# A change to a kernel

A Trainium2 kernel in raw Bass for eight cores. Each change is traced through the code before it is run; then its result is given, and at the end why.

## The inputs

From the reference program:

~~~python
D_MODEL = 2048
BATCH = 4
SEQ = 2048
DEPTH = 1
DEC_BATCH = 128
DEC_SEQ = 1
PAST_LEN = 16384
D_MIX = D_MODEL
D_GDN = D_MIX // 2
D_POOL = D_MIX - D_GDN
GDN_HEAD_DIM = 128
GDN_HEADS = D_GDN // GDN_HEAD_DIM
D_QKV = 3 * D_GDN
CONV_W = 4
CHUNK = 64
POOL_WINDOWS = (2, 4, 8, 16)
POOL_GROUPS = len(POOL_WINDOWS)
POOL_GROUP_DIM = D_POOL // POOL_GROUPS
POOL_BUF = max(POOL_WINDOWS) - 1
D_FF = 4 * D_MODEL
N_IN = D_QKV + D_GDN + 2 * GDN_HEADS + D_POOL
EPS = 1e-6
def setup_inputs(seed: int = 0) -> dict:
    key = jax.random.key(seed)
    ks = jax.random.split(key, 20)
    f32 = jnp.float32
    nrm = lambda k, shape, scale: jax.random.normal(k, shape, f32) * scale
    gain = lambda k, n: 1.0 + 0.05 * jax.random.normal(k, (DEPTH, n), f32)
    return {
        "x_prompt": nrm(ks[0], (BATCH, SEQ, D_MODEL), 1.0),
        "x_sample": nrm(ks[1], (DEC_BATCH, DEC_SEQ, D_MODEL), 1.0),
        "state_gdn": nrm(ks[2], (DEPTH, DEC_BATCH, GDN_HEADS, GDN_HEAD_DIM, GDN_HEAD_DIM), 0.1),
        "state_conv": nrm(ks[3], (DEPTH, DEC_BATCH, CONV_W - 1, D_QKV), 1.0),
        "state_pool": nrm(ks[4], (DEPTH, DEC_BATCH, POOL_BUF, D_POOL), 1.0),
        "norm_pre_mix": gain(ks[5], D_MODEL),
        "w_in": nrm(ks[6], (DEPTH, D_MODEL, N_IN), D_MODEL ** -0.5),
        "conv_w": nrm(ks[7], (DEPTH, CONV_W, D_QKV), CONV_W ** -0.5),
        "a_log": jnp.log(jax.random.uniform(ks[8], (DEPTH, GDN_HEADS), f32, 1.0, 16.0)),
        "dt_bias": nrm(ks[9], (DEPTH, GDN_HEADS), 0.1),
        "norm_gdn_out": gain(ks[10], GDN_HEAD_DIM),
        "w_pool": nrm(ks[11], (DEPTH, POOL_GROUPS, POOL_GROUP_DIM, POOL_GROUP_DIM), POOL_GROUP_DIM ** -0.5),
        "pool_scale": 1.0 + 0.1 * jax.random.normal(ks[12], (DEPTH, D_POOL), f32),
        "w_out": nrm(ks[13], (DEPTH, D_MIX, D_MODEL), D_MIX ** -0.5),
        "norm_post_mix": gain(ks[14], D_MODEL),
        "norm_pre_mlp": gain(ks[15], D_MODEL),
        "w_up": nrm(ks[16], (DEPTH, D_MODEL, D_FF), D_MODEL ** -0.5),
        "w_down": nrm(ks[17], (DEPTH, D_FF, D_MODEL), D_FF ** -0.5),
        "norm_post_mlp": gain(ks[18], D_MODEL),
    }
~~~

## The kernel

This version passes the check below. Parts that the changes do not touch are left out, as marked.

~~~python
from contextlib import ExitStack
import numpy as np
import concourse.bass as bass
import concourse.mybir as mybir
from concourse.bass_utils import run_bass_kernel_spmd
F32 = mybir.dt.float32
BF16 = mybir.dt.bfloat16
AF = mybir.ActivationFunctionType
ALU = mybir.AluOpType
D = 2048
NIN = 5136
TP = 1024
# ... lines 13 to 19 left out
UB = ((0, 347), (347, 347), (694, 346))
# ... lines 21 to 34 left out
KQVN = {"q": 0, "k": 1, "v": 2}
# ... lines 36 to 39 left out
DV_A = ["A"] + ["Z%d" % l for l in LEV] + ["kd"]
DV_B = ["A"] + ["Z%d" % l for l in LEV] + ["kd", "intra"]
# ... lines 42 to 67 left out
SV = ([x + str(h) + str(q) for h in H2 for x, q4 in (("x", 3), ("a", 5)) for q in range(q4)]
      + ["z%d%d%d" % (a, q, x) for a in H2 for q in H2 for x in H2]
      + ["m0", "m1", "sil", "sq", "nrm", "qs", "gd0", "gd1", "eb", "qk", "qkc", "kq0", "kq1", "ks", "dl0", "dl1", "dl2", "os0", "qk2", "os1", "osq",
         "rso", "os2", "os3", "mix", "dt0", "dt1"] + ["p%d%d" % (g, x) for g in range(4) for x in H2] + ["ke0", "ke1"])
SA = ["e0", "e1", "e2", "l0", "l1", "b0", "b1", "eg", "r0", "r1"] + ["pl%d" % k for k in range(8)]
SP = (["x%d%d" % (h, q) for h in H2 for q in range(3)] + ["z%d%d" % (a, q) for a in H2 for q in H2] + ["sq", "gd", "qk"]
      + ["S%d" % t for t in range(TS)] + ["os", "t0", "t1", "pl"])
sv_ = lambda name: SV.index(name) + 1
# ... lines 76 to 79 left out
class Plan:
    def __init__(self):
        self.items, self.units, self.banks = [], [], []
        self.last = {}
        self.rot = {}
        self.n = dict(cv=0, v=0, kk=0, raw=0, u=0, pp=0, tr=0)
        self.acc_user = {}
    def take(self, ph, sem, cnt):
        prev = self.last.get(ph)
        self.last[ph] = (sem, cnt)
        return prev
    def unit(self, kind, c0):
        self.units.append(dict(kind=kind, c0=c0, end=None))
        return len(self.units) - 1
    def wbank(self, u, low, high, sem, cnt, **kw):
        k = self.rot.get((low, high), 0)
        self.rot[(low, high)] = k + 1
        ph = low + k % (high - low)
        b = dict(idx=len(self.banks), unit=u, ph=ph, prev=self.take(ph, sem, cnt), **kw)
        self.banks.append(b)
        if u is not None:
            self.units[u]["end"] = b["idx"] + 1
        return b
    def proj(self, kind, h, part, bi, u, j):
        t0, n = BLK[bi]
        s = dict(kind=kind, h=h, part=part, bi=bi, t0=t0, n=n, unit=u, j=j, smp=16 if (part == 1 and bi == 2) else 0,
                 halo=0 if kind == "gate" else (16 if kind == "u" else 4), first=(h % 4 == 0 and bi == 0))
        c = self.n
        if kind in KQVN:
# ... lines 109 to 111 left out
            s["acc_free"] = self.acc_user.get(s["cv"] % 4)
# ... lines 113 to 119 left out
        elif kind == "gate":
# ... lines 121 to 127 left out
        if s["smp"] and kind != "gate":
            c["raw"] += 1
        s["bank"], s["done"] = len(self.banks), done
        self.banks.append(dict(idx=s["bank"], unit=u))
        self.units[u]["end"] = s["bank"] + 1
        return s
    def assign(self):
        k, odd = 0, 0
        for x in self.items:
            if x[0] == "nt":
                g = 2 * x[1] + x[2]
                if x[1] < 8:
                    x[3].append((3 + g % 4, ("x_hT", g - 3) if g >= 4 else None))
                else:
                    x[3].append((6, ("x_hT", g) if g > 16 else ("ab_dv", 6)))
            elif x[0] == "pq" and x[2] == 0:
# ... lines 144 to 150 left out
            elif x[0] == "pp":
                x[1]["prev"] = self.take(2, "pp_ac", x[1]["k"] + 1)
    def blocks(self, lst):
        out, todo = [], {}
        for b, spec in enumerate(lst + [None] * 5):
            if spec is not None:
                (kind, h, part, bi, u, j, new, done) = spec
                s = self.proj(kind, h, part, bi, u, j)
                s["new"] = new
                steps = {}
                if kind in KQVN:
                    steps = {"pc1": (1, 0), "pc2": (1, 1), "pc3": (1, 2), "ps0": (1, 3), "ps1": (2, 0), "ps2": (2, 1), "pm": (2, 2)}
                elif kind == "gate":
                    steps = {"ps0": (1, 0), "ps1": (1, 1), "ps2": (1, 2), "pm": (1, 2)}
                if kind == "k":
                    steps.update(pn0=(2, 3), pn1=(3, 1), pn2=(3, 2), pn3=(3, 3), pn4=(4, 0))
                for x, (db, q) in steps.items():
                    todo.setdefault((b + db, q), []).append((x, s))
            for qi in range(4):
                if spec is not None:
                    out.append(("pq", s, qi))
                out += todo.pop((b, qi), [])
            if spec is not None:
                if done:
                    out.append(("w", u))
                if kind == "u" and j == 1:
                    for dch in H2:
                        todo.setdefault((b + 1, 1 + 2 * dch), []).append(("pp", dict(g=h // 2, bi=bi, k=c2(self, "pp", 1), u=s["u"], dch=dch)))
                out.append(("slot", b))
        return out
    def units_of(self, kind, part, hs, c0, order="block"):
        us = [self.unit("w_in", c0 + h * 128) for h in hs[::2]]
        seq = [(ui, j, bi) for ui in range(len(us)) for j in H2 for bi in range(3)]
        if order == "block":
            seq = [(ui, j, bi) for bi in range(3) for ui in range(len(us)) for j in H2]
        if kind == "u":
            seq = [(ui, j, bi) for ui in range(len(us)) for bi in range(3) for j in H2]
        out = []
        for i, (ui, j, bi) in enumerate(seq):
            out.append((kind, hs[2 * ui + j], part, bi, us[ui], j, all(x[0] != ui for x in seq[:i]), all(x[0] != ui for x in seq[i + 1:])))
        return out
    def chunk(self, n):
        main = n >= 16
        lane = 3 + n % 2
        bank = lambda sem, cnt: (lane, self.take(lane, sem, cnt))
        gd, ga = "gd%d" % (n % 2), "ga%d" % (n % 2)
        n1 = [("gK", n) + bank(gd, V_(n, "A")), ("gI", n) + bank(ga, A_(n, "IL"))]
        n2 = []
        for l in LEV:
            (n1 if l < 3 else n2).append(("gW", n) + bank(ga, A_(n, "W%d" % l)) + (l,))
            (n1 if l < 3 else n2).append(("gZ", n) + bank(gd, V_(n, "Z%d" % l)) + (l,))
        n2 += [("gk", n), ("gD", n) + bank(gd, V_(n, "kd"))]
        if main:
            n2.append(("gQ", n) + bank(gd, V_(n, "intra")))
        if n + 2 < 32:
            n2.append(("gf", n + 2))
        return n1, n2
    def chain(self, n):
        main = n >= 16
        bank = lambda sem, cnt: (5, self.take(5, sem, cnt))
        c = [("gX", n) + bank("ca", CA_(n, "X")), ("gy", n) + bank("ca", CA_(n, "y")), ("gS", n) + bank("cd", CD_(n, "S"))]
        if main:
            c.append(("go", n, 6, self.take(6, "cd", CD_(n, "Fin"))))
        c.append(("gB", n))
        if main:
            c += [("gR", n) + bank("ca", CA_(n, "Ln")), ("gF", n)]
        return c
def c2(pl, k, n):
# ... lines 219 to 224 stand in the diff
    pos, acc = [0] * len(lists), [0.0] * len(lists)
    while any(pos[k] < len(l) for k, l in enumerate(lists)):
        k = min((k for k, l in enumerate(lists) if pos[k] < len(l)), key=lambda k: acc[k] / tot[k])
        x = lists[k][pos[k]]
        out.append(x)
# ... lines 230 to 247 stand in the diff
        out, b = [], 0
        for x in items:
            if lo <= b < hi:
                out.append(x)
            if x[0] == "slot":
                b += 1
        return out
    def pre(t, last):
        return ntile(t) + ([("x", t + 2), ("na", t + 2)] if t + 2 < last else [])
    second = {}
    W_Q, W_K, W_V, W_G, W_U = 0, 1024, 2048, 3072, 4112
    G0, G1 = [0, 1, 2, 3], [4, 5, 6, 7]
    it += [("x", 0), ("x", 1), ("na", 0), ("na", 1), ("w", None)]
    allb = pl.blocks(pl.units_of("k", 0, G0, W_K)
                     + pl.units_of("v", 0, G0, W_V) + pl.units_of("k", 0, G1, W_K) + pl.units_of("v", 0, G1, W_V)
                     + pl.units_of("k", 1, G0, W_K) + pl.units_of("v", 1, G0, W_V) + pl.units_of("q", 1, G0, W_Q)
                     + pl.units_of("gate", 1, G0, W_G) + pl.units_of("k", 1, G1, W_K) + pl.units_of("v", 1, G1, W_V) + pl.units_of("q", 1, G1, W_Q)
                     + pl.units_of("gate", 1, G1, W_G) + pl.units_of("u", 1, list(range(8)), W_U))
    for t in range(3):
        it += pre(t, 8)
    it += weave(slots(allb, 0, 4), pre(3, 8) + pre(4, 8) + pre(5, 8))
# ... lines 269 to 297 stand in the diff
    for ph in range(8):
        pl.last[ph] = None
    wo = [pl.unit("w_out", (x // 2, x % 2)) for x in range(3)]
    for p, n4 in [(p, n4) for n4 in range(4) for p in H2] + [(p, n4) for p in range(2, 9) for n4 in range(4)]:
        t = MID[p]
        b = pl.wbank(wo[min(2 * n4 + 1, 2)] if n4 < 2 else None, 2, 8, "o_ev", len(out) + 1)
        if n4 == 0:
            pl.units[wo[0]]["end"] = b["idx"] + 1
        out.append(dict(bank=b["idx"], n4=n4, t=t, p=p, i=len(out)))
        if t == 8 and n4 == 3:
            for q in range(4):
                comb.append(dict(bank=pl.wbank(None, 2, 8, "z_cb", len(comb) + 1)["idx"], q=q))
    def comb4(low):
        for q in range(4):
            comb.append(dict(bank=pl.wbank(None, low, 8, "z_cb", len(comb) + 1)["idx"], q=q))
    for G in range(8):
        us = [pl.unit("w_up", G * 1024 + k * 256) for k in range(4)]
        order = [(k, c0, n, j) for k in range(4) for j in H2 for c0, n in UB]
        if G == 0:
            order = [(k, c0, n, j) for c0, n in UB for k in H2 for j in H2] + order[12:]
        seen = set()
        for k, c0, n, j in order:
            b = pl.wbank(us[k], 2 if G == 0 and k < 2 and c0 < 694 else 0, 8, "f_re", len(up) + 1)
            up.append(dict(bank=b["idx"], i=len(up), unit=us[k], G=G, fc=k * 2 + j, j=j, c0=c0, n=n, new=k not in seen))
            seen.add(k)
        if G < 7:
            for n4 in range(4):
                w = pl.unit("w_down", (G, n4))
                for i in range(9):
                    b = pl.wbank(w, 0, 8, "f_dn", len(down) + 1)
                    down.append(dict(bank=b["idx"], i=len(down), unit=w, G=G, n4=n4, t=i, new=(i == 0)))
        else:
            for i in (8, 0, 1, 2, 3, 4, 5, 6, 7):
                for n4 in (2, 3, 0, 1):
                    b = pl.wbank(None, 0, 8, "f_dn", len(down) + 1)
                    down.append(dict(bank=b["idx"], i=len(down), unit=None, G=G, n4=n4, t=i, new=False))
                if i == 0:
                    comb4(0)
    return pl, out, up, down, comb
def build_program():
# ... lines 338 to 365 left out
    NV, NK, NCV, NPP, NUB = PL.n["v"], PL.n["kk"], PL.n["cv"], PL.n["pp"], PL.n["u"]
    with ExitStack() as st:
        sb = lambda n, s, d: st.enter_context(nc.sbuf_tensor(n, s, d))
        SEM = {}
        def sem(n):
            SEM[n] = st.enter_context(nc.semaphore(n))
            return SEM[n]
        pb = [st.enter_context(nc.psum_tensor("pb%d" % i, [128, 512], F32)) for i in range(8)]
# ... lines 374 to 420 left out
        for lane in H2:
            Ep.append(a1f(512))
            o = off[0]
            Em.append(a1f(512))
            IL.append(arena1b[:, 2 * o:2 * o + 512])
            Wb.append(arena1b[:, 2 * o + 512:2 * o + 1024])
            for lst in (Eb, DTB, DTBs, At, kg, qg, kd, intra):
                lst.append(a1b(512))
        Xb, yb, osq, qsq = (a1b(512) for _ in range(4))
        rsw, rg = a1f(512), a1f(512)
        acc = [a1f(400) for _ in range(4)]
# ... lines 432 to 434 left out
        assert off[0] <= 25152, off[0]
        uraw, uA, uB = [acc[0], acc[1]], rs, rk
        uw = [[acc[2 + k].bitcast(BF16)[:, x * 400:(x + 1) * 400] for x in H2] for k in H2]
# ... lines 438 to 457 left out
        assert o <= 6144, o
# ... lines 459 to 471 left out
        nrm = arena1[:, 18688:20736]
# ... lines 473 to 490 left out
        gp, ga, gd, gq, ge, fa, fo, gk = ([sem(x + "0"), sem(x + "1")] for x in ("gp", "ga", "gd", "gq", "ge", "fa", "fo", "gk"))
        cp, ca, cd, co, wp_d = sem("cp"), sem("ca"), sem("cd"), sem("co"), sem("wp_d")
        t_pe, t_dv, t_tl, t_out = sem("t_pe"), sem("t_dv"), sem("t_tl"), sem("t_out")
        s_p, s_v, s_a, dl_d = sem("s_p"), sem("s_v"), sem("s_a"), sem("dl_d")
# ... lines 495 to 512 left out
        V_END = sv_("ke1")
# ... lines 514 to 519 left out
        W_OUT0 = [i for i, u in enumerate(UNITS) if u["kind"] == "w_out"][0]
        def wo_tile(x):
            return wbuf[(W_OUT0 + x) % NW] if x < 3 else wox[x - 3]
        def w_tile(s):
            if s["unit"] is not None:
# ... lines 525 to 528 left out
        for it in ITEMS:
            if it[0] == "pq" and it[2] == 3:
                s = it[1]
                key = (s["kind"], s["part"], s["h"] // 4, s["bi"])
                if s["kind"] == "k":
                    DONE[key] = s["kk"] + 1
                elif "v" in s:
                    DONE[key] = s["v"] + 1
                else:
                    ud += 2 + s["h"] // 2 + (2 if s["bi"] == 0 else 0)
# ... lines 539 to 544 left out
        block = st.enter_context(nc.Block())
        @block.tensor
        def _(e):
            def free(prev):
                if prev is not None:
                    e.wait_ge(SEM[prev[0]], prev[1])
            def quarter(s, qi):
# ... lines 552 to 557 left out
                c0 = HC + s["t0"] - s["halo"]
                n = s["n"] + s["halo"] + s["smp"]
# ... lines 560 to 635 left out
            for it in ITEMS:
                k = it[0]
                if k == "pq":
                    quarter(it[1], it[2])
                elif k == "nt":
                    ntile(it[1], it[2], it[3][0])
                elif k == "pn1":
# ... lines 643 to 647 left out
                elif k == "ab1":
# ... lines 649 to 660 left out
                elif k == "ab2":
                    part = it[1]
                    e.wait_ge(ab_ac, 12 if part else 4)
                    e.wait_ge(ab_dv, 11 if part else 2)
                    e.matmul(out=pb[6][:, 0:64], lhsT=utri[:], rhs=gw[:], start=True, stop=True)
                    e.matmul(out=pb[6][:, 64:128], lhsT=onesf[:], rhs=gw[:], start=True, stop=True).then_inc(ab_mm, 1)
                elif k == "ab3":
                    part = it[1]
                    e.wait_ge(ab_dv, 14 if part else 5)
                    e.wait_ge(ab_ac, 14 if part else 6)
                    e.transpose(out=pb[6][0:64, 0:128], in_=gcs[:], identity=identf[:]).then_inc(ab_mm, 1)
                elif k == "pp":
                    s = it[1]
                    t0, n = BLK[s["bi"]]
                    e.wait_ge(u_dv, U_END[s["u"]])
                    e.wait_ge(u_dv, U_END[s["u"] - 1])
                    if s["k"] == 0:
                        e.wait_ge(wp_d, 16)
                    free(s["prev"])
                    for x in H2:
                        ins = e.matmul(out=pb[2][:, 0:n], lhsT=wpl[:, s["g"], x, s["dch"] * 128:(s["dch"] + 1) * 128],
                                       rhs=uw[(s["u"] // 2) % 2][x][:, 0:n], start=(x == 0), stop=(x == 1))
                    ins.then_inc(pp_mm, 1)
                elif k == "sx":
                    h, q = it[1], it[2]
# ... lines 686 to 693 stand in the diff
                    ins.then_inc(s_p, 1)
                elif k == "sz":
                    a, q = it[1], it[2]
                    e.wait_ge(st_d[a], 32)
                    e.wait_ge(s_v, sv_("z%d%d1" % ((2 * a + q - 1) // 2, (2 * a + q - 1) % 2)) if a + q else sv_("x12"))
                    for x in range(4):
                        ins = e.transpose(out=pb[6][:, x * 120:(x + 1) * 120], in_=spc[a][:, (q * 4 + x) * 128:(q * 4 + x + 1) * 128],
                                          identity=identf[0:120, 0:120])
                    ins.then_inc(s_p, 1)
                elif k == "sF":
                    e.wait_ge(s_v, sv_("sq"))
                    free(bank7)
                    e.matmul(out=pb[7][:, 256:512], lhsT=onesb[:], rhs=sqs[:, :, :].rearrange("p c t -> p (c t)"), start=True, stop=True).then_inc(s_p, 1)
                elif k == "sH":
                    e.wait_ge(s_v, sv_("gd1"))
                    e.wait_ge(s_a, sa_("l0"))
                    e.matmul(out=pb[7][:, 256:512], lhsT=onesf[0:16, :], rhs=gd_[:, :, :, :].rearrange("t a h u -> t (a h u)"), start=True,
                             stop=True).then_inc(s_p, 1)
                elif k == "sJ":
                    e.wait_ge(s_v, sv_("qk"))
                    e.wait_ge(s_a, sa_("eg"))
                    e.matmul(out=pb[7][:, 256:384], lhsT=onesf[:], rhs=qk[:, :, :].rearrange("p h t -> p (h t)"), start=True, stop=True).then_inc(s_p, 1)
                elif k == "sS":
                    t = it[1]
                    e.wait_ge(s_v, sv_("kq1"))
# ... lines 719 to 722 left out
                elif k == "sL":
                    e.wait_ge(s_v, sv_("osq"))
                    e.matmul(out=pb[7][:, 256:384], lhsT=onesb[:], rhs=sqs[:, 0:8, :].rearrange("p h t -> p (h t)"), start=True, stop=True).then_inc(s_p, 1)
                elif k == "sO":
                    e.wait_ge(s_v, sv_("dt0") if it[1] else sv_("mix"))
# ... lines 728 to 730 left out
                elif k == "sP":
                    e.wait_ge(s_v, sv_("p31"))
# ... lines 733 to 737 left out
                elif k[0] == "g" and k not in ("gf", "gk", "gB", "gF"):
# ... lines 739 to 743 left out
                    if k == "gK":
# ... lines 745 to 748 left out
                    elif k == "gD":
                        free(prev)
                        heads(lambda h, s: e.transpose(out=pbh[ph][:, s], in_=KT[g][:, h, t0:t0 + 128], identity=identb[:])).then_inc(gp[l], 1)
                    elif k == "gI":
                        e.wait_ge(gd[l], V_(n, "A"))
# ... lines 754 to 758 left out
                    elif k == "gQ":
# ... lines 760 to 763 left out
                    elif k == "gW":
# ... lines 765 to 772 left out
                    elif k == "gZ":
# ... lines 774 to 776 left out
                    elif k == "gX":
                        e.wait_ge(gk[l], OG_(n, "kg"))
# ... lines 779 to 788 left out
                    elif k == "gy":
# ... lines 790 to 793 left out
                    elif k == "go":
                        e.wait_ge(ca, CA_(n, "y"))
                        e.wait_ge(gd[l], V_(n, "intra"))
                        e.wait_ge(gk[l], OG_(n, "qg"))
# ... lines 798 to 802 left out
                    elif k == "gS":
# ... lines 804 to 807 left out
                    elif k == "gR":
# ... lines 809 to 876 left out
        def _(e):
            def conv(s, jj):
                ps = pb[BANKS[s["bank"]]["ph"]]
                ch, a = KQVN[s["kind"]] * 8 + s["h"], acc[s["cv"] % 4][:, 0:s["n"]]
# ... lines 881 to 884 left out
                cw = pvec[:, PV_CONV + ch * 4 + jj:PV_CONV + ch * 4 + jj + 1]
                e.scalar_tensor_tensor(out=a, in0=ps[:, 1 + jj:1 + jj + s["n"]], scalar=cw, in1=a, op0=ALU.mult, op1=ALU.add).then_inc(p_tp, 1)
            def silu(s):
# ... lines 888 to 890 left out
                if s["kind"] == "gate":
                    n += s["smp"]
                    if s["first"] and s["h"] == 0:
# ... lines 894 to 897 left out
                a = acc[s["cv"] % 4][:, 0:n]
# ... lines 899 to 902 left out
                if s["first"] and s["part"]:
# ... lines 904 to 906 left out
            def knorm(s):
                kk, g = s["kk"], s["h"] // 4
                e.wait_ge(n_ln, 2 * kk + 2)
                if s["first"] and s["part"]:
                    for l in H2:
                        e.wait_ge(gp[l], P_(8 * g + 6 + l, "D"))
                e.tensor_tensor(out=KT[g][:, s["h"] % 4, s["t0"]:s["t0"] + s["n"]], in0=acc[s["cv"] % 4][:, 0:s["n"]], in1=rk[kk % 2][:, 0:s["n"]],
                                op=ALU.mult).then_inc(n_kh, 1)
            def pool_in(s):
# ... lines 916 to 920 left out
                while q < win:
# ... lines 922 to 933 left out
                if s["bi"] == 0:
# ... lines 935 to 943 left out
            def post(i, z, fv, xres):
# ... lines 945 to 947 left out
                e.scalar_tensor_tensor(out=fv[0:r, :], in0=fv[0:r, :], scalar=rs_, in1=nrm[0:r, :], op0=ALU.mult, op1=ALU.mult).then_inc(z_st, 1)
# ... lines 949 to 954 left out
            def merge(c, dst):
                e.wait_ge(mm, c["bank"] + 1)
                e.tensor_copy(out=dst[0:16, c["q"] * 512:(c["q"] + 1) * 512], in_=pb[BANKS[c["bank"]]["ph"]][0:16, 0:512]).then_inc(z_cb, 1)
# ... lines 958 to 969 left out
            for it in ITEMS:
                k = it[0]
                if k == "pq" and it[2] == 3:
# ... lines 973 to 976 left out
                elif k == "pm":
                    silu(it[1])
                elif k == "pn4":
                    knorm(it[1])
                elif k == "na":
# ... lines 982 to 985 left out
                elif k == "nt":
# ... lines 987 to 992 left out
                elif k == "hc":
# ... lines 994 to 996 left out
                elif k == "ab1":
# ... lines 998 to 1014 left out
                elif k == "ab2":
# ... lines 1016 to 1023 left out
                elif k == "ab3":
# ... lines 1025 to 1030 left out
                elif k == "sx":
                    h, q = it[1], it[2]
                    e.wait_ge(s_p, sp_("x%d%d" % (h, q)))
                    if h:
                        e.wait_ge(s_v, sv_("a04"))
                    c0 = ((3 * h + q) % 2) * 256
                    e.tensor_copy(out=stT[:, q * 4:q * 4 + 4, :], in_=pb[6][:, c0:c0 + 192].rearrange("p (k t) -> p k t", k=4)).then_inc(s_v, 1)
                elif k == "sy":
                    h = it[1]
                    stv = stT.rearrange("p c (t j) -> p c t j", j=3)
                    hc = slice(12 * h, 12 * h + 12)
                    e.wait_ge(s_v, sv_("x%d2" % h))
                    for jj in range(3):
                        cw = cwv[:, hc, jj:jj + 1].to_broadcast([128, 12, 16])
                        if jj == 0:
                            e.tensor_tensor(out=spre[:, hc, :], in0=stv[:, :, :, 0], in1=cw, op=ALU.mult).then_inc(s_v, 1)
                        else:
                            e.wait_ge(s_v, sv_("a%d%d" % (h, 2 * jj - 2)))
                            e.tensor_tensor(out=sttmp, in0=stv[:, :, :, jj], in1=cw, op=ALU.mult).then_inc(s_v, 1)
                            e.wait_ge(s_v, sv_("a%d%d" % (h, 2 * jj - 1)))
                            e.tensor_tensor(out=spre[:, hc, :], in0=spre[:, hc, :], in1=sttmp, op=ALU.add).then_inc(s_v, 1)
                elif k == "sz":
# ... lines 1053 to 1059 left out
                elif k == "sA":
                    e.wait_ge(cp, CP_(23, "S"))
                    e.tensor_tensor(out=smp, in0=rawtail[:, 0:24, 16:32], in1=cwv[:, :, 3:4].to_broadcast([128, 24, 16]), op=ALU.mult).then_inc(s_v, 1)
                    e.wait_ge(s_v, sv_("m0"))
                    e.tensor_tensor(out=smp, in0=smp, in1=spre[:], op=ALU.add).then_inc(s_v, 1)
                elif k == "sE":
                    e.wait_ge(s_a, sa_("e2"))
                    e.tensor_tensor(out=smp, in0=smp, in1=stmp, op=ALU.mult).then_inc(s_v, 1)
                    e.wait_ge(s_v, sv_("sil"))
                    e.tensor_tensor(out=sqs, in0=smp[:, 0:16, :], in1=smp[:, 0:16, :], op=ALU.mult).then_inc(s_v, 1)
                elif k == "sG":
                    e.wait_ge(s_a, sa_("l1"))
                    e.tensor_tensor(out=smp[:, 0:16, :], in0=smp[:, 0:16, :], in1=stmp[:, 0:16, :], op=ALU.mult).then_inc(s_v, 1)
                    e.wait_ge(s_v, sv_("nrm"))
                    e.tensor_scalar_mul(out=smp[:, 0:8, :], in0=smp[:, 0:8, :], scalar1=128.0 ** -0.5).then_inc(s_v, 1)
                elif k == "sH":
# ... lines 1076 to 1079 left out
                elif k == "sI":
                    e.wait_ge(s_a, sa_("eg"))
                    e.tensor_copy(out=egb[:, 1, :, :].rearrange("p h t -> p (h t)"), in_=pb[7][:, 384:512]).then_inc(s_v, 1)
                elif k == "sJ":
                    e.wait_ge(s_v, sv_("qs"))
                    e.tensor_tensor(out=qk, in0=smp[:, 0:8, :], in1=smp[:, 8:16, :], op=ALU.mult).then_inc(s_v, 1)
                elif k == "sK":
# ... lines 1087 to 1090 left out
                elif k == "sL":
# ... lines 1092 to 1094 left out
                    e.wait_ge(s_v, sv_("ks"))
                    e.tensor_tensor(out=dl, in0=ksq[:, :, :, 0], in1=egb[:, 0, :, :], op=ALU.mult).then_inc(s_v, 1)
                    e.wait_ge(s_v, sv_("dl0"))
                    e.tensor_tensor(out=dl, in0=smp[:, 16:24, :], in1=dl, op=ALU.subtract).then_inc(s_v, 1)
                    e.wait_ge(s_v, sv_("dl1"))
                    e.tensor_tensor(out=dl, in0=dl, in1=egb[:, 1, :, :], op=ALU.mult).then_inc(s_v, 1)
                    e.tensor_tensor(out=osT, in0=ksq[:, :, :, 1], in1=egb[:, 0, :, :], op=ALU.mult).then_inc(s_v, 1)
                    e.wait_ge(s_v, sv_("os0"))
                    e.tensor_tensor(out=qk, in0=qk, in1=dl, op=ALU.mult).then_inc(s_v, 1)
                    e.wait_ge(s_v, sv_("qk2"))
                    e.tensor_tensor(out=osT, in0=osT, in1=qk, op=ALU.add).then_inc(s_v, 1)
                    e.wait_ge(s_v, sv_("os1"))
                    e.tensor_tensor(out=sqs[:, 0:8, :], in0=osT, in1=osT, op=ALU.mult).then_inc(s_v, 1)
                elif k == "sM":
# ... lines 1109 to 1111 left out
                elif k == "sN":
                    e.wait_ge(s_a, sa_("r1"))
                    e.tensor_tensor(out=osT, in0=osT, in1=rso, op=ALU.mult).then_inc(s_v, 1)
                    e.wait_ge(s_v, sv_("os2"))
                    e.tensor_scalar_mul(out=osT, in0=osT, scalar1=pvec[:, PV_GDNOUT:PV_GDNOUT + 1]).then_inc(s_v, 1)
                    e.wait_ge(s_v, sv_("os3"))
                    e.wait_ge(p_mul, DONE["gate", 1, 1, 2])
                    e.tensor_tensor(out=mixT[:, 0:8, TP:NM], in0=osT, in1=mixT[:, 0:8, TP:NM], op=ALU.mult).then_inc(s_v, 1)
                elif k == "sO":
                    e.wait_ge(s_p, sp_("t%d" % it[1]))
                    e.tensor_copy(out=dtm[:, it[1] * 512:(it[1] + 1) * 512], in_=pb[7][0:16, :]).then_inc(s_v, 1)
                elif k == "sP":
                    e.wait_ge(p_raw, PL.n["raw"])
                    for g in range(4):
# ... lines 1126 to 1128 left out
                        e.wait_ge(s_v, sv_("p%d0" % g))
# ... lines 1130 to 1135 left out
                elif k[0] == "g" and k not in ("gf", "gk", "gB"):
                    n = it[1]
                    part, g, c, l = where(n)
                    main = part == 1
                    t0, w0 = c * 128, ws(n)
                    ps = h4(pb[it[2]][:, :]) if len(it) > 2 else None
                    if k == "gK":
                        e.wait_ge(gp[l], P_(n, "K"))
                        if main:
# ... lines 1145 to 1149 left out
                        e.tensor_tensor(out=h4(At[l]), in0=ps, in1=h4((DTBs if main else DTB)[l]), op=ALU.mult).then_inc(gd[l], 1)
                    elif k == "gD":
# ... lines 1152 to 1154 left out
                        e.wait_ge(ab_ac, 14 if main else 6)
                        e.tensor_tensor(out=h4(kd[l]), in0=h4(pbh[it[2]][:, 0:512]), in1=bch(kde[part][:, w0:w0 + 4]), op=ALU.mult).then_inc(gd[l], 1)
                    elif k == "gQ":
# ... lines 1158 to 1160 left out
                    elif k == "gZ":
# ... lines 1162 to 1165 left out
                    elif k == "gS":
# ... lines 1167 to 1175 left out
                    elif k == "gF":
# ... lines 1177 to 1216 left out
            for p in range(9):
                if MID[p] == 8:
                    for c in COMB[0:4]:
                        merge(c, ffr[p % 3])
# ... lines 1221 to 1248 left out
                        e.tensor_copy(out=dv, in_=pb[BANKS[s["bank"]]["ph"]][:, 0:512]).then_inc(f_dn, 1)
# ... lines 1250 to 1252 left out
                        e.tensor_tensor(out=dv, in0=dv, in1=pb[BANKS[s["bank"]]["ph"]][:, 0:512], op=ALU.add).then_inc(f_dn, 1)
# ... lines 1254 to 1263 left out
        def _(e):
            def tap0(s):
                ps = pb[BANKS[s["bank"]]["ph"]]
                ch = KQVN[s["kind"]] * 8 + s["h"]
                e.wait_ge(mm, s["bank"] + 1)
                if s["smp"]:
                    e.activation(out=rawtail[:, ch, :], in_=ps[:, 4 + 240:4 + 272], func=AF.Copy).then_inc(p_raw, 1)
                if s["acc_free"]:
                    e.wait_ge(SEM[s["acc_free"][0]], s["acc_free"][1])
                e.activation(out=acc[s["cv"] % 4][:, 0:s["n"]], in_=ps[:, 1:1 + s["n"]], func=AF.Copy,
                             scale=pvec[:, PV_CONV + ch * 4:PV_CONV + ch * 4 + 1]).then_inc(p_t0, 1)
# ... lines 1275 to 1293 left out
            def ksquare(s):
# ... lines 1295 to 1298 left out
                e.activation(out=sq[kk % 2][:, 0:n], in_=acc[s["cv"] % 4][:, 0:n], func=AF.Square).then_inc(n_sq, 1)
# ... lines 1300 to 1311 left out
            for it in ITEMS:
# ... lines 1313 to 1380 left out
                elif k == "gf":
# ... lines 1382 to 1384 left out
                    if n >= 2:
                        e.wait_ge(gk[l], OG_(n - 2, "qg", "kg"))
# ... lines 1387 to 1389 left out
                    if n >= 2:
                        e.wait_ge(gd[l], V_(n - 2, "intra", "A"))
# ... lines 1392 to 1395 left out
                elif k == "sB":
                    e.wait_ge(s_v, sv_("m1"))
# ... lines 1398 to 1418 left out
                elif k == "sM":
                    e.wait_ge(s_v, sv_("rso"))
# ... lines 1421 to 1423 left out
                elif k == "sP":
                    e.wait_ge(s_p, sp_("pl"))
# ... lines 1426 to 1464 left out
            def square_in(i, z, src, junk):
# ... lines 1466 to 1468 left out
                st = zst[0:r, z % 2:z % 2 + 1]
                if z:
                    e.wait_ge(z_ss, z)
                e.activation(out=junk[0:r, :], in_=src[0:r, :], func=AF.Square, accum_out=st).then_inc(z_rs, 1)
                e.wait_ge(z_rs, 2 * z + 1)
                e.activation(out=st, in_=st, func=AF.Ln, scale=1.0 / D, bias=epst[0:r, 0:1]).then_inc(z_rs, 1)
                e.wait_ge(z_rs, 2 * z + 2)
                e.activation(out=st, in_=st, func=AF.Exp, scale=-0.5).then_inc(z_ss, 1)
# ... lines 1477 to 1525 left out
        def _(e):
            def aff(t, pattern, cm, op, fill, k):
                e.wait_ge(c_pool, k)
                e.affine_select(out=t[:], in_=t[:], pattern=pattern, compare_op=op, fill=fill, base=0, channel_multiplier=cm).then_inc(c_pool, 1)
# ... lines 1530 to 1535 left out
            def w_load(i):
                u = UNITS[i]
                if i >= NW:
                    e.wait_ge(mm, UNITS[i - NW]["end"])
# ... lines 1540 to 1562 left out
            for it in ITEMS:
# ... lines 1564 to 1578 left out
                elif k == "wx":
                    e.wait_ge(mm, UNITS[N1 - 1]["end"])
                    for x in range(3, 7):
                        w_out_in(x // 2, x % 2, wox[x - 3], w_x[x - 3])
                elif k == "gf":
# ... lines 1584 to 1589 left out
                    if part:
                        e.wait_ge(fa[l], FA_(n, "DTB"))
                        if n >= 18:
                            e.wait_ge(gd[l], V_(n - 2, "A"))
                        e.tensor_tensor(out=h4(DTBs[l]), in0=h4(DTB[l]), in1=bc4(ustr[:]), op=ALU.mult).then_inc(fo[l], 1)
                elif k == "gk":
                    n = it[1]
                    part, g, c, l = where(n)
                    main, t0 = part == 1, c * 128
# ... lines 1599 to 1601 left out
                    e.tensor_tensor(out=h4(kg[l]), in0=KT[g][:, :, t0:t0 + 128], in1=h4(Eb[l]), op=ALU.mult).then_inc(gk[l], 1)
                    if main:
# ... lines 1604 to 1606 left out
                        e.tensor_tensor(out=h4(qg[l]), in0=QT[g][:, :, t0:t0 + 128], in1=h4(Eb[l]), op=ALU.mult).then_inc(gk[l], 1)
                elif k == "gK":
                    n = it[1]
                    part, g, c, l = where(n)
                    e.wait_ge(gd[l], V_(n, "A"))
# ... lines 1612 to 1614 left out
                elif k == "gR":
# ... lines 1616 to 1618 left out
                    e.wait_ge(p_mul, done("gate", n))
# ... lines 1620 to 1632 left out
            for n4 in H2:
                e.wait_ge(mm, UNITS[NU - NW + n4]["end"])
                w_down_in(7, n4, wbuf[(NU + n4) % NW], w_l[1 + n4])
        @block.sync
        def _(e):
            for it in ITEMS:
# ... lines 1639 to 1659 left out
                elif k == "sT":
                    t = it[1]
                    if t < 2:
                        for l in H2:
                            e.wait_ge(gp[l], P_(22 + l, "Q"))
                            e.wait_ge(gk[l], OG_(22 + l, "qg"))
# ... lines 1666 to 1668 left out
                elif k == "sO" and it[1] == 1:
                    e.wait_ge(s_v, sv_("dt1"))
# ... lines 1671 to 1688 left out
            e.dma_start(out=nrm, in_=nrm_post.ap()[0]).then_inc(z_n[0], 16)
# ... lines 1690 to 1709 left out
            e.dma_start(out=nrm, in_=nrm_post.ap()[1]).then_inc(z_n[1], 16)
# ... lines 1711 to 1745 left out
def _prep(inputs):
# ... lines 1747 to 1759 left out
    for c in range(8):
# ... lines 1761 to 1769 left out
        for g in range(4):
            pos = s * TP + np.arange(16)
            rows[RB_INVC + g * 16:RB_INVC + (g + 1) * 16] = 1.0 / np.minimum(pos + 1, 2 << g)
        m = dict(shared)
        m.update(xall=xall, rows_bc=np.broadcast_to(rows, (128, RB)).copy(),
                 st_gdn=f("state_gdn")[0, c * TS:(c + 1) * TS], st_conv=f("state_conv")[0, c * TS:(c + 1) * TS].reshape(TS * 3, 3072),
                 st_pool=f("state_pool")[0, c * TS:(c + 1) * TS].reshape(TS * 15, 1024))
# ... lines 1777 to 1779 left out
def kernel(**inputs):
# ... lines 1781 to 1788 left out
    pp = np.zeros((1, 4, 15, 1024), np.float32)
# ... lines 1790 to 1805 left out
~~~

## The check

Each version is built for the chip and then run in the instruction-level simulator with its race detector on. The run must end, and the outputs must be finite and agree with the reference within bounds. A version can fail by a data race, a semaphore race, a deadlock, NaN or inf, wrong values, a read of memory that it has not written, or a refusal by the build. The simulator fills memory that was never written with NaN and refuses most reads of bytes that still belong to an earlier tile.

## Change 1, to the kernel above

~~~diff
--- before.py
+++ after.py
@@ -219,6 +219,16 @@
     pl.n[k] += n
     return pl.n[k] - n
 COST = dict(pq=0.75, nt=1.25, sS=2.5, sF=0.5, sO=1.5, sx=0.5, sz=0.6, ab1=8.0, pn1=0.2, pp=0.8, gK=0.4, gD=0.4, gI=0.8, gQ=0.4, gW=0.4, gZ=0.4, gX=0.8, gy=0.4, gS=0.4, go=0.8, gR=0.5)
+STEP = dict(nt=(0.3, "V", 1.1), na=(0, "A", 2.5, "V", 1.1), hc=(0, "V", 0.3), ab1=(1.5, "V", 0.4, "A", 1.5), ab2=(0.5, "V", 0.8, "A", 0.5), ab3=(0.3, "V", 0.3),
+            pc1=(0, "V", 0.57), pc2=(0, "V", 0.57), pc3=(0, "V", 0.57), ps0=(0, "A", 0.5), ps1=(0, "A", 0.5), ps2=(0, "A", 0.5), pm=(0, "V", 0.65),
+            pn0=(0, "A", 0.5), pn1=(0.3,), pn2=(0, "A", 0.53), pn3=(0, "A", 0.5), pn4=(0, "V", 0.55), pp=(0.4, "A", 0.6),
+            gf=(0, "A", 0.6, "P", 1.25, "A", 1.6, "P", 1.25), gK=(0.32, "V", 0.7, "P", 1.2), gI=(0.65, "A", 0.6), gW=(0.32, "A", 0.6), gZ=(0.32, "V", 0.7),
+            gk=(0, "P", 2.4), gD=(0.32, "V", 0.7), gQ=(0.32, "V", 0.7), gX=(0.65, "A", 0.6), gy=(0.32, "A", 0.6), gS=(0.32, "V", 1.4), go=(0.65, "A", 1.2),
+            gB=(0, "A", 0.6), gR=(0.7, "A", 1.2, "P", 1.2), gF=(0, "V", 0.7), sx=(0.6, "V", 0.4), sy=(0, "V", 1.5), sz=(0.6, "V", 0.8), sS=(1.8,),
+            sA=(0, "V", 0.8), sB=(0, "A", 0.5), sC=(0, "A", 0.5), sD=(0, "A", 0.5), sE=(0, "V", 0.8), sF=(0.5, "A", 0.8), sG=(0, "A", 0.5, "V", 0.6),
+            sH=(0.5, "V", 0.6), sI=(0, "A", 0.3, "V", 0.3), sJ=(0.3, "V", 0.3), sK=(0, "V", 0.7), sL=(0.3, "V", 2.2), sM=(0, "V", 0.3, "A", 0.6),
+            sN=(0, "V", 0.8), sO=(0.8, "V", 0.6))
+HOP = 0.1
 def weave(*lists):
     out = []
     tot = [max(sum(COST.get(x[0], 0.0) for x in l), 0.1) for l in lists]
@@ -230,18 +240,165 @@
         pos[k] += 1
         acc[k] += COST.get(x[0], 0.0)
     return out
+class Order:
+    def __init__(self, last):
+        self.t = dict(T=0.0, A=0.0, V=0.0, P=0.0)
+        self.end = {}
+        self.last = last
+        self.users = []
+    def key(self, x):
+        k = x[0]
+        if k == "pq":
+            return ("pq", x[1]["bank"], x[2])
+        if k[0] == "p":
+            return (k, x[1]["k"] if k == "pp" else x[1]["bank"])
+        if k in ("gW", "gZ"):
+            return (k, x[1], x[4])
+        if k == "nt":
+            return (k, x[1], x[2])
+        return x[:2] if k[0] == "g" else tuple(x)
+    def needs(self, x):
+        k = x[0]
+        if k == "pq":
+            if x[2] == 0 and len(self.users) >= 3:
+                return [self.users[-3]]
+            return []
+        if k[0] == "p" and k != "pp":
+            s = x[1]
+            b = s["bank"]
+            gate = s["kind"] == "gate"
+            before = dict(pc1=("pq", b, 3), pc2=("pc1", b), pc3=("pc2", b), ps0=("pq", b, 3) if gate else ("pc3", b), ps1=("ps0", b), ps2=("ps1", b),
+                          pm=("ps2", b), pn0=("pm", b), pn1=("pn0", b), pn2=("pn1", b), pn3=("pn2", b), pn4=("pn3", b)) if k in STEP else {}
+            r = [before[k]] if k in before else []
+            if s["first"] and s["part"]:
+                g = s["h"] // 4
+                if k == "pm" and s["kind"] in ("v", "q"):
+                    r.append(("gB", 8 * g + 7))
+                if k == "pn4":
+                    r += [("gD", 8 * g + 6), ("gD", 8 * g + 7)]
+            return r
+        if k == "na":
+            return [("sz", 1, 1)] if x[1] >= 8 else []
+        if k == "nt":
+            return [("na", x[1])]
+        if k == "wp":
+            return [("gF", 23)]
+        if k == "sA":
+            return [("gF", 23), ("gf", 25)]
+        if k == "sx":
+            return [("s0",)] + ([("sx", (3 * x[1] + x[2] - 1) // 3, (x[2] - 1) % 3)] if x[1] + x[2] else [])
+        if k == "sz":
+            return [("s1",)] if x[1] + x[2] == 0 else [("sz", (2 * x[1] + x[2] - 1) // 2, (2 * x[1] + x[2] - 1) % 2)]
+        if k == "sS":
+            return [("sT", x[1])]
+        if k[0] != "g":
+            return []
+        n = x[1]
+        p, g, bi = n // 16, (n // 8) % 2, (n % 8) // 3
+        blk = lambda kind, step: (step, self.last[kind, p, g, bi])
+        main = n >= 16
+        r = []
+        if k == "gf":
+            r = [("ab3", p)] + ([("gZ", n - 2, 5)] if n >= 2 else [])
+        elif k == "gK":
+            r = [blk("k", "pn4"), ("gf", n)] + ([("gQ" if n >= 18 else "gD", n - 2)] if n >= 2 else []) + ([("gB", n - 3)] if n >= 3 else [])
+            if n >= 19:
+                r.append(("gF", n - 3))
+        elif k == "gI":
+            r = [("gK", n)]
+        elif k == "gW":
+            r = [("gI", n)] if x[4] == 0 else [("gZ", n, x[4] - 1)]
+        elif k == "gZ":
+            r = [("gW", n, x[4])]
+        elif k == "gk":
+            r = [("gf", n)] + ([("gF" if n >= 18 else "gB", n - 2)] if n >= 2 else []) + ([blk("q", "pm")] if main else [])
+        elif k == "gD":
+            r = [("gF" if n >= 18 else "gB", n - 2)] if n >= 2 else []
+        elif k == "gQ":
+            r = [blk("q", "pm")]
+        elif k == "gX":
+            r = [("gk", n), blk("v", "pm")] + ([("gB", n - 1)] if n else []) + ([("gF", n - 1)] if n >= 17 else [])
+        elif k == "gy":
+            r = [("gX", n), ("gZ", n, 5)]
+        elif k == "gS":
+            r = [("gy", n), ("gD", n)]
+        elif k == "go":
+            r = [("gy", n), ("gQ", n)]
+        elif k == "gB":
+            r = [("gS", n)]
+        elif k == "gR":
+            r = [("go", n), blk("gate", "pm")]
+        elif k == "gF":
+            r = [("gR", n)]
+        return r
+    def ready(self, x):
+        r = self.needs(x)
+        if any(y not in self.end for y in r):
+            return None
+        st = self.steps(x)
+        t = max([self.end[y] + HOP for y in r], default=0.0)
+        if x[0] in ("s0", "s1", "sT", "x") or not (st[0] or len(st) > 1):
+            return 0.0
+        return max(0.0, t - self.t["T"]) if st[0] else max(0.0, t - max(self.t["T"], self.t[st[1]]))
+    def steps(self, x):
+        if x[0] != "pq":
+            return STEP.get(x[0], (0,))
+        s = x[1]
+        pe = 0.61 * (s["n"] + s["halo"]) / 388
+        if x[2] < 3 or s["kind"] == "gate":
+            return (pe,)
+        if s["kind"] == "u":
+            return (pe, "A", 0.55, "V", 0.67 * (2 + s["h"] // 2))
+        return (pe, "A", 0.54)
+    def put(self, x):
+        st = self.steps(x)
+        t = max([self.end[y] + HOP for y in self.needs(x)], default=0.0)
+        if st[0]:
+            t = self.t["T"] = max(self.t["T"], t) + st[0]
+        for eng, us in zip(st[1::2], st[2::2]):
+            t = self.t[eng] = max(self.t[eng], t + HOP) + us
+        self.end[self.key(x)] = t + {"x": 7.0, "s0": 20.0, "s1": 12.0, "sT": 6.0}.get(x[0], 0.0) + (self.t["T"] if x[0] in ("x", "s0", "s1", "sT") else 0.0)
+        if x[0] == "pq" and x[2] == 0:
+            s = x[1]
+            self.users.append({"gate": ("pm", s["bank"]), "u": ("pq", s["bank"], 3)}.get(s["kind"], ("pc3", s["bank"])))
+    def merge(self, lists, share):
+        out = []
+        tot = [max(sum(self.steps(x)[0] for x in l), 0.1) for l in lists]
+        pos, acc, base = [0] * len(lists), [0.0] * len(lists), [None] * len(lists)
+        for l in lists:
+            assert len(l)
+        while any(pos[k] < len(l) for k, l in enumerate(lists)):
+            left = [k for k, l in enumerate(lists) if pos[k] < len(l)]
+            wait = {k: self.ready(lists[k][pos[k]]) for k in left}
+            open_ = [k for k in left if wait[k] is not None]
+            assert open_, [lists[k][pos[k]][:2] for k in left]
+            far = lambda k: base[k] + (share[k] - base[k]) * acc[k] / tot[k]
+            for k in open_:
+                if base[k] is None:
+                    base[k] = max(0.0, min([far(y) for y in left if base[y] is not None], default=0.0)) if out else 0.0
+            k = min(open_, key=lambda k: (wait[k] if wait[k] > 0.15 else 0.0, far(k)))
+            x = lists[k][pos[k]]
+            self.put(x)
+            out.append(x)
+            pos[k] += 1
+            acc[k] += self.steps(x)[0]
+        return out
 def tables():
     pl = Plan()
     it = pl.items
     def ntile(t):
         return [("nt", t, half, []) for half in H2]
-    def gdn(p0):
-        out = []
+    def streams(p0):
+        lanes, ch = [[], []], []
         for n in range(8 * p0, 8 * p0 + (8 if p0 < 3 else 10)):
+            if n - 1 in second:
+                lanes[(n - 1) % 2] += second.pop(n - 1)
             if n < 32:
                 first, second[n] = pl.chunk(n)
-            out += weave(first if n < 32 else [], second.pop(n - 1, []), pl.chain(n - 2) if n >= 2 else [])
-        return out
+                lanes[n % 2] += first
+            if n >= 2:
+                ch += pl.chain(n - 2)
+        return lanes[0], lanes[1], ch
     def abs_(part):
         return [("ab1", part), ("ab2", part), ("ab3", part)]
     def slots(items, lo, hi):
@@ -269,29 +426,28 @@
     it += weave(slots(allb, 4, 8), pre(6, 8) + pre(7, 8))
     it += weave(slots(allb, 8, 13), abs_(0))
     it += [("gf", 0), ("gf", 1)]
+    last = {}
+    for x in allb:
+        if x[0] == "pq" and x[2] == 3:
+            last[x[1]["kind"], x[1]["part"], x[1]["h"] // 4, x[1]["bi"]] = x[1]["bank"]
+    order = Order(last)
+    for x in it:
+        order.put(x)
     early = [("s0",)] + [x for h in H2 for x in [("sx", h, q) for q in range(3)] + [("sy", h)]]
     early += [("s1",)] + [("sz", a, q) for a in H2 for q in H2]
-    it += weave(slots(allb, 13, 48) + [("x", 8), ("x", 9), ("na", 8), ("na", 9)], gdn(0), [("-",)] + early)
+    it += order.merge([slots(allb, 13, 48) + [("x", 8), ("x", 9), ("na", 8), ("na", 9)], early, *streams(0)], [1.0, 0.7, 1.0, 1.0, 1.0])
     nrm = [("hc",)] + pre(8, 17) + pre(9, 17) + pre(10, 17)
     nrm += weave(slots(allb, 48, 52), pre(11, 17) + pre(12, 17) + pre(13, 17))
     nrm += weave(slots(allb, 52, 56), pre(14, 17) + pre(15, 17) + pre(16, 17))
     nrm += weave(slots(allb, 56, 68), abs_(1)) + slots(allb, 68, 84)
-    it += weave(nrm, gdn(1))
-    it += weave(slots(allb, 84, 132), gdn(2))
+    it += order.merge([nrm, *streams(1)], [1.0] * 4)
+    it += order.merge([slots(allb, 84, 132), *streams(2)], [1.0] * 4)
     late = [("s" + x,) for x in "ABCDEFGHIJ"] + [("sT", 0), ("sT", 1), ("sK",)]
     for t in range(TS):
         late += [("sS", t)] + ([("sT", t + 2)] if t + 2 < TS else [])
     late += [("sL",), ("sM",), ("sN",), ("sO", 0), ("sO", 1)]
-    g3 = gdn(3)
-    cut3 = [x for x, i in enumerate(g3) if i == ("gB", 23)][0] + 1
-    w3 = slots(allb, 132, 144) + [("wp",)] + slots(allb, 144, 168) + [("wx",)] + slots(allb, 168, 999)
-    costs = [sum(COST.get(x[0], 0.0) for x in l) for l in (g3[:cut3], g3)]
-    acc, part = 0.0, 0
-    while acc < sum(COST.get(x[0], 0.0) for x in w3) * 1.15 * costs[0] / costs[1]:
-        acc += COST.get(w3[part][0], 0.0)
-        part += 1
-    it += weave(w3[:part], g3[:cut3])
-    it += weave(weave(w3[part:], late), g3[cut3:])
+    w3 = slots(allb, 132, 144) + [("wp",)] + slots(allb, 144, 999) + [("wx",)]
+    it += order.merge([w3, late, *streams(3)], [0.85, 1.0, 1.0, 1.0, 1.0])
     it += [("sP",), ("sQ",)]
     pl.assign()
     out, up, down, comb = [], [], [], []
@@ -686,8 +842,8 @@
                     e.wait_ge(st_d[h], 16)
                     e.wait_ge(ab_dv, 6)
                     i6 = 3 * h + q
-                    if i6 >= 2:
-                        e.wait_ge(s_v, sv_("x%d%d" % ((i6 - 2) // 3, (i6 - 2) % 3)))
+                    if i6:
+                        e.wait_ge(s_v, sv_("x%d%d" % ((i6 - 1) // 3, (i6 - 1) % 3)))
                     for x in range(4):
                         ins = e.transpose(out=pb[6][:, (i6 % 2) * 256 + x * 48:(i6 % 2) * 256 + (x + 1) * 48], in_=stc[h][:, (q * 4 + x) * 128:(q * 4 + x + 1) * 128],
                                           identity=identf[0:48, 0:48])
~~~

### Trace

1. The hunks, in order.
   - `STEP`, `HOP`: per-item time estimates, read only while the list is built.
   - `class Order`: a list scheduler (`needs`, `ready`, `put`, `merge`). It changes the global item order and no operands.
   - `streams` replaces `gdn`: two lane lists (PSUM banks 3 and 4) and one chain list (banks 5 and 6).
   - The merges in `tables`: sections 0 to 3. `late` becomes its own list, the `cut3` logic goes, and `("wx",)` moves behind the trailing `pp` items too.
   - `sx` on TensorE: waits for evacuation `i6-1` from `i6=1`, instead of `i6-2` from `i6=2`. Bank 6, `s_v`.

2. The `sx` wait. At i6=1 the wait is `sv_("x00")`=1, at i6=2 `x01`=2, and at i6=3 `x02`=3. At i6=4 it is `x10`, which SV places after a00..a04, so 9. The VectorE `x10` waits for `a04`=8, made by `sy` 0. In `early`, `sy` 0 stands between `sx 0 2` and `sx 1 0`, so every producer is listed earlier. The wait is stronger than the old one; TensorE no longer fills one half of bank 6 while VectorE reads the other. By the Trainium skill, two engines in one bank and quadrant collide even at disjoint columns, so this removes a hazard.

3. Does `streams` keep each lane's item order equal to its bank and count order? `chunk(n)` takes lane 3+n%2 for all of n1 and then n2, in ascending n. The list for lane 0 is first 0, second 0 (appended at n=1), first 2, and so on. At p0=1, n=8 appends second 7 to lane 1, ahead of first 9. At p0=3, n=32 appends second 31, and n=33 finds no 32. The last chain is 31. `prev` therefore always names an earlier item of the same lane. The counts on `gd[l]`, `ga[l]` and `gk[l]` are per lane, in A, Z, kd, intra order, and hold. The chain is one ascending list, so `ca` and `cd` hold.

4. Do single-list counters survive? `slots(allb, ...)` ranges are contiguous (13–48, 48–84, 84–132, 132–144, 144–999), so `mm`, `p_mul` and `n_kh` keep their order. `early` and then `late` keep SV and SP order. `merge` never reorders within a list.

5. Can the builder raise a KeyError or hit its assertion? `put` on the prefix looks up `needs` directly. `nt t` needs `("na", t)`: na 0 and 1 come first, and `pre(t)` adds na t+2. `gf 0` needs `("ab3", 0)`, which is woven in before. `pq` needs `users[-3]`: that block's pc3 sits at (b+1, quarter 2), ahead of pq b+3. Keys match: `nt` is cut to three entries, `gW`/`gZ` use x[4], and other g items use two entries. `far` is called only where `base` is set, since open lists get one first. No list is empty.

6. Does the merge stall across sections? Section 0 needs k G0 `pn4`, at latest in slot 15, and v G0, all before slot 48. gf 8 lies in second 6, emitted at n=7. In section 1, gf 16 lies in second 14 and needs `("ab3", 1)`, which is in the same merge. `pn4` of block 48 needs gD 6 and gD 7, the latter in second 7 of the same section. v's first `pm` at block 60 needs gB 7, from chain 7 at n=9. In section 2, gR 16 needs gate blocks 84–96, and block 108 needs gB 15. In section 3, `wp` needs gF 23, from chain 23 at n=25, and chain 23 uses gate G0, already done. No cycle appears.

7. KT reuse: is `knorm` ordered after Pool's `gk` read? The printed wait covers only `gp` "D" of chunks 8g+6 and 8g+7, and D does not wait for Pool. The first write is bi=0, tokens 0–383, read by chunks 0–2, long finished. Tokens 896–1023, read by gk 7, are written from block 56, whose `pn4` is in slot 60. By then nrm is roughly 40% through and the lanes are near chunk 11. gK 10 needs gB 7, and gB 7 follows gS 7, gy 7 and gX 7, the last waiting `OG_(n, "kg")`. VectorE's gS 7 precedes that `knorm` in its queue, which carries the order. This rests on merge progress, with a wide margin.

8. Can lane n overwrite what gy(n-2) reads? `gK` needs gB(n-3), not gB(n-2), which looks one short. In the old weave gK, gI, gW0 and gZ0 of n already stood ahead of gy(n-2) in a non-main step: chain total 1.6 puts gy at 0.5, and first total 3.6 puts gZ0 at 0.44. So the operand of gy cannot be a two-deep buffer written by gK. The need at distance 3 would fit three slots, but the deciding lines are left out. kg, qg and kd are held at distance 2 by `gk` and `gD`; intra follows because gQ stands behind gD.

9. Could `sN` be issued before its producer? VectorE waits `DONE["gate", 1, 1, 2]`, made by VectorE's own `pm` of block 143, and `needs` has no entry for sN. If sN came first, VectorE would hang. That `pm` falls in slot 144, just behind `wp`, which opens on gF 23; `late` also opens on gF 23 (and gf 25). `late` must then place sixteen `sS` of 1.8 before sN, near its far end, whereas that `pm` lies near 0.28 in w3. The margin is large.

10. `na 8` and bank 6: `needs` puts it behind `sz 1 1`, so its VectorE part follows that evacuation in the queue, and nt 8 waits on it. `early` has share 0.7 and its modelled DMA delays total 32 against about 85 of blocks, so it ends before x 8. `go` first occurs in section 2, after nt and ab.

11. `wx` moved later: Pool waits `UNITS[N1-1]["end"]`, already met by earlier pq items, so later is only safer. `pp` takes bank 2 in list order inside `assign`. The switching of pq banks is in unprinted lines, and the old order interleaved late with pq too.

12. Weighing. Semaphore orders survive because each counter's producers stay in one list, and `needs` places the cross-list producers that the printed waits ask for, that of `sN` apart (step 9). The riskiest new access is `knorm` over KT against Pool's `gk`; gK's need on gB(n-3), together with `e.wait_ge(gk[l], OG_(n, "kg"))` in gX, covers it only as long as the merge progress of step 7 holds. The remaining doubt is an unprinted wait or aliased buffer that `needs` omits, which would show as a deadlock or a data race. The forecast is that it passes.

Verdict before the run: it passes the check (chance of passing: 69 in 100).

### Result

The version passed the check. It also gave the right result on a Trainium2 chip.

## Why change 1 passed

A near version failed with a data race:

~~~text
PsumBankConflict: PSUM bank conflict (core 0): DVE READ(pb6) and the earlier PE WRITE(pb6) both use PSUM bank 6, partitions 0-31, and nothing orders them: the earlier instruction is PE instruction #563 and engine DVE is only synchronized with PE instructions through #555.
Prior Instruction I-718 :  PE Matmult out=[dt.float32@pb6_set+400:[[512, 128], [1, 48]]] in=[dt.float32@identf_set:[[128, 48], [1, 48]], dt.float32@arena1_set+9088:[[25152, 48], [1, 128]]] start_tensor_calc=True stop_tensor_calc=True is_transpose=True tile_size=(64, 128) tile_position=(0, 0)  update:S[s_p]++1
[cut]
~~~

From that version to this one (the hunks that bear on the fault; 2 others are left out):

~~~diff
--- before.py
+++ after.py
@@ -287,5 +287,5 @@
             return [("gF", 23), ("gf", 25)]
         if k == "sx":
-            return [("s0",)] + ([("sx", (3 * x[1] + x[2] - 2) // 3, (3 * x[1] + x[2] - 2) % 3)] if 3 * x[1] + x[2] >= 2 else [])
+            return [("s0",)] + ([("sx", (3 * x[1] + x[2] - 1) // 3, (x[2] - 1) % 3)] if x[1] + x[2] else [])
         if k == "sz":
             return [("s1",)] if x[1] + x[2] == 0 else [("sz", (2 * x[1] + x[2] - 1) // 2, (2 * x[1] + x[2] - 1) % 2)]
@@ -843,6 +843,6 @@
                     e.wait_ge(ab_dv, 6)
                     i6 = 3 * h + q
-                    if i6 >= 2:
-                        e.wait_ge(s_v, sv_("x%d%d" % ((i6 - 2) // 3, (i6 - 2) % 3)))
+                    if i6:
+                        e.wait_ge(s_v, sv_("x%d%d" % ((i6 - 1) // 3, (i6 - 1) % 3)))
                     for x in range(4):
                         ins = e.transpose(out=pb[6][:, (i6 % 2) * 256 + x * 48:(i6 % 2) * 256 + (x + 1) * 48], in_=stc[h][:, (q * 4 + x) * 128:(q * 4 + x + 1) * 128],
~~~

The place most easily broken is bank 6 in the `sx` items. Their transposes alternate between two 256-column halves. With the wait at `i6-2`, TensorE may fill one half while VectorE still copies out the other.

The near version's message shows this. The write at `pb6_set+400` is column 256 + 3·48, the last transpose of an odd `i6`, and it increments `s_p`. VectorE reads `pb6` while synchronized with PE only through #555, not #563. The read's columns are not printed. The copy of `i6` itself waits for this transpose's `s_p` count, and the transpose has already waited for any copy before `i6-1`. Among the `sx` copies that leaves the one of `i6-1`, from the other half.

The rule is in the message (one bank, same partitions, nothing orders them) and in the Trainium skill's PSUM page: two engines on one bank and quadrant collide even at disjoint columns.

This version closes it with `if i6: e.wait_ge(s_v, sv_("x%d%d" % ((i6 - 1) // 3, (i6 - 1) % 3)))`. Each fill after the first now follows the previous evacuation, and `needs` lists the same predecessor, so the item order supports the wait.

The kernel before the change also waited at `i6-2`. There `early` was woven with `gdn(0)`; likely TensorE items between two `sx`, such as `gI` with `e.wait_ge(gd[l], V_(n, "A"))`, waited on later VectorE work and so covered the copy.

The trace in hindsight. The forecast was right. Step 2 decided it: it recounts as `x00`=1, `x01`=2, `x02`=3, `x10`=9 after `a04`=8, and names the half-bank collision that the near version met. Step 6 has one slip that changes nothing: the `gate` blocks of G0 are 84 to 95, and `gR` 16 needs only the `pm` of the last one with `bi` 0, block 87. Step 8 rested on left-out lines; the printed `for lane in H2` builds `IL` and `Wb` two deep. Step 11 left the `pq` bank switch to unprinted lines, and the shares in steps 9 and 10 lean on block sizes not printed. The pass settles in the simulator that no `needs` entry is missing in a way that hangs or races, and the chip gave the right result. Step 12 named `knorm` as riskiest, while the near version broke at `sx`.

To carry over. When a change reorders the items around a PSUM bank shared by halves, check that each fill waits for the other half's evacuation too. An unrelated wait that covered it in the old order may be gone.
